# A change to a kernel

A Trainium2 kernel in raw Bass. Each change is traced through the code before it is run; then its result is given, and at the end why.

## The inputs

From the reference program:

~~~python
D_MODEL = 2048
BATCH = 1
SEQ = 256
DEPTH = 1
DEC_BATCH = 8
DEC_SEQ = 4
PAST_LEN = 1024
PAGE_SIZE = 128
HEAD_DIM = 64
D_MIX = D_MODEL
D_ATT = D_MIX // 4
D_SSD = D_MIX // 2
D_LRU = D_MIX - D_ATT - D_SSD
H_ATT = D_ATT // HEAD_DIM
H_SSD = D_SSD // HEAD_DIM
SSD_GROUPS = 2
SSD_STATE = 128
SSD_CHUNK = 128
CONV_W = 4
SSD_CONV_DIM = D_SSD + 2 * SSD_GROUPS * SSD_STATE
LRU_BLOCKS = D_LRU // HEAD_DIM
LRU_BW = D_LRU // LRU_BLOCKS
LRU_C = 8.0
D_FF = ((8 * D_MODEL // 3 + 127) // 128) * 128
Q_BLOCK = 128
RMS_EPS = 1e-6
IN_SIZES = (D_ATT, D_ATT, D_ATT, H_ATT, D_SSD, SSD_CONV_DIM, H_SSD, D_LRU, D_LRU)
N_IN = sum(IN_SIZES)
kernel_name = "hymba_fox_ssd_rglru_macaron_step"
F32 = jnp.float32
~~~

The reference program's inputs, by name, type and shape:

~~~text
x_prompt: float32 [1, 256, 2048]
x_sample: float32 [8, 4, 2048]
cache_k: float32 [1, 80, 128, 8, 64]
cache_v: float32 [1, 80, 128, 8, 64]
cache_logf: float32 [1, 80, 128, 8]
page_table: int32 [8, 8]
state_ssd: float32 [1, 8, 16, 64, 128]
state_ssd_conv: float32 [1, 8, 3, 1536]
state_lru: float32 [1, 8, 512]
state_lru_conv: float32 [1, 8, 3, 512]
ffn1_norm: float32 [1, 2048]
ffn1_w_gate: float32 [1, 2048, 5504]
ffn1_w_up: float32 [1, 2048, 5504]
ffn1_w_down: float32 [1, 5504, 2048]
mix_norm: float32 [1, 2048]
w_in: float32 [1, 2048, 5144]
fox_b_f: float32 [1, 8]
ssd_conv_w: float32 [1, 4, 1536]
ssd_conv_b: float32 [1, 1536]
ssd_dt_bias: float32 [1, 16]
ssd_a_log: float32 [1, 16]
ssd_d: float32 [1, 16]
ssd_norm: float32 [1, 1024]
lru_conv_w: float32 [1, 4, 512]
lru_conv_b: float32 [1, 512]
lru_w_a: float32 [1, 8, 64, 64]
lru_b_a: float32 [1, 512]
lru_w_x: float32 [1, 8, 64, 64]
lru_b_x: float32 [1, 512]
lru_lambda: float32 [1, 512]
w_out: float32 [1, 2048, 2048]
ffn2_norm: float32 [1, 2048]
ffn2_w_gate: float32 [1, 2048, 5504]
ffn2_w_up: float32 [1, 2048, 5504]
ffn2_w_down: float32 [1, 5504, 2048]
final_norm: float32 [2048]
~~~

## The kernel

This version passes the check below. Parts that the changes do not touch are left out, as marked.

~~~python
from contextlib import ExitStack
import numpy as np
import concourse.bass as bass
from concourse import mybir
F32 = mybir.dt.float32
F32R = mybir.dt.float32r
I32 = mybir.dt.int32
ACT = mybir.ActivationFunctionType
ALU = mybir.AluOpType
AX = mybir.AxisListType
P = 128
D = 2048
KT = D // P
NP_, ND, NT = 256, 8, 4
# ... lines 15 to 51 left out
def build(nc, I, O):
    ctx = ExitStack()
    sems = {}
    def sem(name):
        if name not in sems:
            sems[name] = ctx.enter_context(nc.semaphore(name))
        return sems[name]
# ... lines 59 to 171 left out
    h0t = over("gT", "h0t", [P, 2, 512])
    sst = over("gT", "sst", [P, 2, 512])
    ys = over("raw", "ys", [P, 512])
    xw = over("uT", "xw", [P, DSSD], F32R)
    bsp = over("ctmp", "bsp", [P, 256], F32R)
    lrs = over("lwa", "lrs", [P, 512])
    gsq = over("cbm", "gsq", [P, 2, NS])
    fin.at += 4 * KT * N
    yT = Plan(nc, AT["xn_hi"], AT["xn_lo"])("yT", [P, KT, N])
    ynat = fin("ynat", [P, 3, D])
    spare = over("sq", "spare", [P, 512])
    bank = [ctx.enter_context(nc.psum_tensor(f"bank{i}", [P, 512], F32)) for i in range(8)]
    X_BANK = (bank[1:5], bank[6:8] + bank[0:2])
    STAT = 7
    seg, at = {}, 0
    for f in range(2):
        for g, n in enumerate(GROUPS):
            for what, m in (("up", 2 * n), ("down", KT)):
                seg[what, f, g] = at
                at += m
        if f == 0 and MIX:
            seg["in"], seg["out"] = at, at + IN_TILES
            at += IN_TILES + OUT_TILES
    FF0 = {(f, g): f * FT + sum(GROUPS[:g]) for f in range(2) for g in range(3)}
    XA0 = {(f, g): (f * 3 + g) * KT + f * MIX * OUT_TILES for f in range(2) for g in range(3)}
    XO0 = 3 * KT
    NORM = {"ffn1": (0, 0, 0), "mix": (1, XO0, 1), "ffn2": (1 + MIX, XA0[1, 0], 2), "final": (2 + MIX, XA0[1, 2] + KT, 3)}
    FN = [NORM["ffn1"][0], NORM["ffn2"][0]]
    def cols(w, k0, nk, c0, width=P):
        rows = w.rearrange("(k p) c -> p k c", p=P)
        return rows[:, k0:k0 + nk, bass.ds(c0, width)]
    def tile_ap(buf, slot, nk):
        return buf[:, slot, 0:nk * P]
    WG = [I["ffn1_w_gate"][0], I["ffn2_w_gate"][0]]
    WU = [I["ffn1_w_up"][0], I["ffn2_w_up"][0]]
    WD = [I["ffn1_w_down"][0], I["ffn2_w_down"][0]]
    IN0, OUT0 = seg["in"], seg["out"]
    T_Q, T_K, T_V, T_X, T_U, T_G, T_Z = 1, 5, 9, 13, 25, 29, 33
    IN_COL = [O_F] + [o + P * j for o, c in ((O_Q, 4), (O_K, 4), (O_V, 4), (O_XBC, 12), (O_U, 4), (O_G, 4), (O_Z, 8))
                      for j in range(c)]
    x_save = nc.dram_tensor("x_save", [P, KT, N], F32, kind="Internal").ap()
    suf_d = nc.dram_tensor("suf_d", [ND, H_ATT, PAST], F32, kind="Internal").ap()
    SC, CS, WDC = 0, 1, 2
    SR = slice(32, 48)
    SQ = [slice(NS * r, NS * (r + 1)) for r in range(4)]
    def sampled(ap):
        return ap.rearrange("p (b t) -> p b t", t=NT)
    def strided(ap, at, *dims):
        return bass.AP(ap.tensor, ap.offset + at, [list(ap.ap[0])] + [list(d) for d in dims])
    def windows(ap, at):
        return strided(ap, at, (HC + NT, ND), (1, NT))
    STEPS = [("in", 0), ("in", 1), ("in", 2), ("gates", 0), ("in", 3), ("gates", 1), ("in", 4), ("series",), ("in", 5)]
    STEPS += [("gates", 2), ("in", 6), ("turn_gates",), ("in", 7), ("lam",), ("in", 8), ("suffix",)]
    STEPS += [("in", t) for t in range(9, T_X + 1)] + [("turn_kv",)]
    tiles = iter(range(T_X + 1, IN_TILES))
    def tile():
        return [("in", next(tiles))]
    for n in range(H_ATT + 2):
        STEPS += [("prompt", n)] + [("keys", n)] * (n < PAGES) + [("keys_end", 0)] * (n == PAGES) + [("max", 0)] * (n > PAGES) + tile()
    STEPS += [("probs", 0)]
    for n in range(PAGES):
        STEPS += [("values", n)] + [("scale", 0)] * (n == PAGES - 1) + [("keys", PAGES + n)] + tile()
    STEPS += [("merge_heads", 0), ("keys_end", 1)] + tile() + [("max", 1)] + tile() + [("probs", 1)]
    for what, pages in (("lru_gates", (8, 9)), ("lru_decay", (10,)), ("lru_scan", (11, 12)), ("lru_out", (13,))):
        values = [("values", n) for n in pages]
        STEPS += values + ([(what,)] + tile() if what == "lru_gates" else tile() + [(what,)])
    STEPS += [("values", 14), ("values", 15), ("scale", 1)] + tile() + [("merge_heads", 1)]
    heads = iter(range(H_SSD + 2))
    def ssd(n):
        return [("ssd", next(heads)) for _ in range(n)]
    STEPS += [("turn_x", b) for b in range(3)] + [("scores",), ("hist", 0), ("hist", 1)] + tile()
    STEPS += [("hist", 2), ("hist", 3), ("mask_b",)] + ssd(2) + tile()
    STEPS += [("merge", 0)] + ssd(2) + [("in", IN_TILES)]
    outs = iter(range(KT))
    units = iter(range(2 * ND + 1))
    def out(n=1):
        return [("out", next(outs)) for _ in range(n)]
    NORM0 = {10: [("ys_scale", 0)], 11: [("ys_turn", 0), ("silu_z",)], 12: [("mean", 0)]}
    for n, h in enumerate(heads):
        j, odd = h // 2 - 2, h % 2
# ... lines 252 to 262 stand in the diff
        names = {"suffix": [("later",)], "turn_gates": [("nat",), ("dec",)],
                 "turn_kv": [(x, b) for b in range(3) for x in "kv"],
                 "keys": [("kt", u) for u in range(4 * i, 4 * i + 4)] if what == "keys" else [],
                 "probs": [("pt", i, q) for q in range(3)], "merge_heads": [("heads", i)],
                 "lru_gates": [(x, c) for c in range(4) for x in ("r", "i")],
                 "hist": [("hist", i)], "lru_out": [("lru_state",)],
                 "turn_x": [("x", i, 0), ("x", i, 1), ("b", i)], "scores": [("cb", 0), ("cb", 1)],
                 "state": [("state", i)], "ys_turn": [("ys", i)], "mean": [("mean", i)]}.get(what, [])
        if what == "prompt":
            names = [("sc", i)] * (i < H_ATT) + [("p", i - 1)] * (1 <= i <= H_ATT) \
                + [("pv", (i - 3) // 2)] * (i >= 3 and i % 2)
        if what == "ssd":
            names = [("acs", i)] * (i < H_SSD) + [("y", (i - 3) // 2)] * (i >= 3 and i % 2)
        if what == "unit":
            names = ([("ht", i)] if i < 2 * ND else []) + ([("up", i - 1)] if i else [])
        for name in names:
            JOB[name] = len(JOB)
    SIDE, side_jobs, side_last = {}, [0, 0, 0, 0], [-4, -3, -2, -1]
    for name, j in JOB.items():
        banks = range(3 if j < JOB["x", 0, 0] else 4)
        r = min(banks, key=lambda q: side_last[q])
        SIDE[name] = r, side_jobs[r]
        side_jobs[r], side_last[r] = side_jobs[r] + 1, j
    def page_of(u):
        return (u // 32 * 4 + u % 4) * PAGES + u % 32 // 4
    def key_slot(n, r):
        if r < 2:
            return kts[:, r, :]
        return kvn[:, r - 2, 0:512] if n else vpages[:, r, :]
    def value_home(slot):
        if slot < 2 * VRING:
            return vpages[:, slot, :]
        return kvn[:, slot - 2 * VRING, 512:] if slot < 10 else kvn[:, 2, 0:512] if slot == 10 else spare[:]
    value_last, VALUE = {}, []
    for u in range(8 * PAGES):
        young = [s for s in range(12) if s not in value_last and (s < VRING or s >= 2 * VRING or u >= 36)]
        slot = young[0] if young else min(value_last, key=value_last.get)
        VALUE.append((slot, value_last.get(slot)))
        value_last[slot] = u
    def in_bank(t):
        return bank[t % 2 if t else 4]
    def side(*name):
        r = SIDE[name][0]
        return bank[5 + r if r < 3 else 4]
    def claim(pe, *name):
        r, before = SIDE[name]
        if before:
            pe.wait_ge(sem(f"side_read{r}"), before)
        return side(*name)
    def side_done(*name):
        return sem(f"side_done{SIDE[name][0]}")
    def side_read(*name):
        return sem(f"side_read{SIDE[name][0]}")
    def take(eng, *name):
        eng.wait_ge(side_done(*name), SIDE[name][1] + 1)
        return side(*name)
    def copied(eng, *name):
        eng.wait_ge(side_read(*name), SIDE[name][1] + 1)
    def load_page(eng, page_to, slot, name, u):
        at = page_of(u)
        page = eng.value_load(pid[0:1, at:at + 1], min_val=0, max_val=POOLP - 1)
        eng.dma_start(page_to, I[name][0].rearrange("n s h d -> (n s) (h d)")[bass.ds(page * PAGE, PAGE), :])\
            .then_inc(sem(f"{name}_loaded{slot}"), 16)
    def h0_of(name, u):
        t = I[name] if name in I else O[name]
        return t[0, 4 * (u % 2):4 * (u % 2) + 4, u // 2 * 2:u // 2 * 2 + 2].rearrange("b e p n -> (e p) b n")
    def masked_b(g, half):
        return bexp[:, 2 * g + half, 1536:2048].rearrange("p (b n) -> p b n", b=4)
    UP1, HI_EARLY, LO_EARLY = seg["up", 1, 0], 5, 6
    HALF = KT * P // 2
    def quarter_of(buf, slot, n):
        return buf[:, slot, n * HALF // 2:(n + 1) * HALF // 2]
    def half_of(buf, slot, late):
        return buf[:, slot, late * HALF:(late + 1) * HALF]
    PARAM_ROWS = ((R_CW, I["ssd_conv_w"][0].rearrange("w (c p) -> (w c) p", p=P)),
            (R_CB, I["ssd_conv_b"][0].rearrange("(c p) -> c p", p=P)),
            (R_LW, I["lru_conv_w"][0].rearrange("w (c p) -> (w c) p", p=P)),
            (R_LB, I["lru_conv_b"][0].rearrange("(c p) -> c p", p=P)),
            (R_BA, I["lru_b_a"][0].rearrange("(c p) -> c p", p=P)),
            (R_BX, I["lru_b_x"][0].rearrange("(c p) -> c p", p=P)),
# ... lines 343 to 357 left out
    def decay_x(eng, b):
        xv = xsn[:, b, :].rearrange("p (h c) -> p h c", c=HD)
        eng.tensor_tensor(xv, xv, spread(nat[:, b, 96 + 32:96 + 48], HD), ALU.mult).then_inc(sem("x_decayed"), 1)
# ... lines 361 to 368 left out
    def _(sp):
# ... lines 370 to 392 left out
        for f in range(2):
# ... lines 394 to 420 left out
            if f == 0 and MIX:
# ... lines 422 to 442 left out
                def value_page_free(u):
# ... lines 444 to 450 left out
                    elif slot >= 2 * VRING:
                        sp.wait_ge(sem("kv_stored"), 16 * 7)
                        take(sp, "pv", H_ATT // 2 - 1)
# ... lines 454 to 460 left out
                for step in STEPS:
                    what, i = step[0], step[-1]
                    if what == "in" and i < IN_TILES:
                        load_mix(i + AHEAD)
                        if i == T_X + 1:
                            for u in range(4):
                                take(sp, "kt", u)
# ... lines 468 to 496 left out
                    elif what == "unit" and i:
# ... lines 498 to 522 left out
    def _(pool):
# ... lines 524 to 585 left out
                           pattern=[[-PAGES, ND], [-1, PAGES]], channel_multiplier=1).then_inc(sem("later_step"), 1)
        pool.wait_ge(sem("masks_step"), 1)
        for g in range(2):
            mv = sampled(masks[:, g, :])
            pool.affine_select(out=mv, in_=mv, compare_op=ALU.is_ge, fill=0.0, base=P * g, pattern=[[-32, ND], [0, NT]],
                               channel_multiplier=1).then_inc(sem("masks_step"), 1)
        pool.wait_ge(sem("masks_step"), 3)
        for g in range(2):
            mv = sampled(masks[:, g, :])
            pool.affine_select(out=mv, in_=mv, compare_op=ALU.is_ge, fill=0.0, base=31 - P * g,
                               pattern=[[32, ND], [0, NT]], channel_multiplier=-1).then_inc(sem("masks_step"), 1)
        pool.dma_start(pid[:], I["page_table"].rearrange("b g -> (b g)").unsqueeze(0)).then_inc(sem("pid_loaded"), 16)
        for r0 in (0, 64):
            pool.dma_start(col[r0:r0 + H_ATT, 1:2], I["fox_b_f"][0].unsqueeze(1)).then_inc(sem("small_loaded"), 16)
        pool.dma_start(col[SR, 1:2], I["ssd_dt_bias"][0].unsqueeze(1)).then_inc(sem("small_loaded"), 16)
        pool.dma_start(col[SR, 2:3], I["ssd_a_log"][0].unsqueeze(1)).then_inc(sem("small_loaded"), 16)
        d = I["ssd_d"]
        for e in range(2):
            half = slice(e * HD, (e + 1) * HD)
            pool.dma_start(dcol[half, :].unsqueeze(2), bass.AP(d.tensor, d.offset + e, [[0, HD], [2, H_SSD // 2], [1, 1]]),
                           allow_slow_non_contiguous=True)\
                .then_inc(sem("small_loaded"), 16)
            for w, name in ((lwa, "lru_w_a"), (lwx, "lru_w_x")):
                pool.dma_start(w[half, :, half], I[name][0].rearrange("(c e) i j -> e i c j", e=2)[e])\
                    .then_inc(sem("small_loaded"), 16)
        pool.wait_ge(sem("pid_loaded"), 16)
        lf_pages = I["cache_logf"][0].rearrange("n s h -> n (s h)")
        for i in range(ND * PAGES):
            page = pool.value_load(pid[0:1, i:i + 1], min_val=0, max_val=POOLP - 1)
            pool.dma_start(lfp[i:i + 1].rearrange("p s h -> p (s h)"), lf_pages[bass.ds(page, 1), :])\
                .then_inc(sem("lf_loaded"), 16)
        sums(1)
        pool.dma_start(x_save, xT[:]).then_inc(sem("x_saved"), 16)
        pool.wait_ge(sem("x_saved"), 16)
        pool.wait_ge(sem("xn_ready"), 2 * KT)
        pool.memset(qblk[:], 0.0)
        pool.memset(maskp[:], 0.0).then_inc(sem("maskp_step"), 1)
        pool.wait_ge(sem("maskp_step"), 1)
        for c in (0, 2):
            pool.affine_select(out=maskp[:, c * P:(c + 1) * P], in_=maskp[:, c * P:(c + 1) * P], compare_op=ALU.is_ge,
                               fill=-BIG, base=0, pattern=[[-1, P]], channel_multiplier=1).then_inc(sem("maskp_step"), 1)
        KO, VO = [O["k_prompt"][0, 0], O["k_sample"][0]], [O["v_prompt"][0, 0], O["v_sample"][0]]
        for step in STEPS:
            what, i = step[0], step[-1]
            if what == "suffix":
                pool.wait_ge(sem("sfx_ready"), 1)
                for b in range(ND):
                    pool.dma_start(suf_d[b].rearrange("h (g s) -> g h s", g=PAGES), sfx[b * PAGES:(b + 1) * PAGES, :, 1:])\
                        .then_inc(sem("suf_stored"), 16)
            elif what == "turn_gates":
                pool.wait_ge(sem("nat_ready"), 1)
                for b in range(2):
                    pool.dma_start(O["logf_prompt"][0, 0, toks(b), :], lfo[:, b, :]).then_inc(sem("kv_stored"), 16)
                pool.dma_start(O["logf_sample"][0].rearrange("b t h -> (b t) h"), lfo[0:NS, 2, :]).then_inc(sem("kv_stored"), 16)
            elif what == "turn_kv":
                for x in "kv":
                    for b in range(3):
                        copied(pool, x, b)
                for o, (po, so) in enumerate((KO, VO)):
                    pool.dma_start(po.rearrange("(b s) h d -> s b (h d)", s=P), kvn[:, 0:2, o * 512:(o + 1) * 512])\
                        .then_inc(sem("kv_stored"), 16)
                    pool.dma_start(so.rearrange("b t h d -> (b t) (h d)"), kvn[0:NS, 2, o * 512:(o + 1) * 512])\
                        .then_inc(sem("kv_stored"), 16)
            elif what == "keys":
                g = i // 8
                if i % 8 == 0:
                    pool.wait_ge(sem("suf_stored"), 16 * ND)
                    if g:
                        pool.wait_ge(sem("scores_read"), g)
                    for q in range(4):
                        src = suf_d[4 * g + q]
                        pool.dma_start(bias[32 * q:32 * (q + 1), :],
                                       bass.AP(src.tensor, src.offset, [[PAST, H_ATT], [0, NT], [1, PAST]]))\
                            .then_inc(sem("bias_loaded"), 16)
            elif what == "mask_b":
                pool.wait_ge(sem("bmask_ready"), 1)
                copied(pool, "b", 2)
                pool.wait_ge(sem("lo_done"), IN0 + IN_TILES)
                for g in range(2):
                    for half in range(2):
# ... lines 666 to 674 stand in the diff
                hb = h0[:, u % 4, :].rearrange("p (b n) -> p b n", b=4)
                pool.tensor_tensor(hb, hb, spread(dec[:, u // 2, 4 * (u % 2):4 * (u % 2) + 4], ST), ALU.mult)\
                    .then_inc(sem("h0_decayed"), 1)
            elif what == "sum_prompt" and i % 4:
                pool.wait_ge(sem("y_squared"), i + 1)
                if i % 4 > 1:
                    pool.wait_ge(sem("prompt_summed"), i // 4 * 3 + i % 4 - 1)
                s = zT[:, i // 4 * 4, 0:NP_]
                pool.tensor_tensor(s, s, zT[:, i, 0:NP_], ALU.add).then_inc(sem("prompt_summed"), 1)
            elif what == "lru_out":
                copied(pool, "lru_state")
                pool.dma_start(O["lru_state_prompt"][0], lrs[0:1, :]).then_inc(sem("lru_stored"), 16)
                pool.dma_start(O["lru_state_sample"][0], lrs[1:1 + ND, :]).then_inc(sem("lru_stored"), 16)
            elif what == "state":
                copied(pool, "state", i)
                pool.dma_start(O["ssd_state_prompt"][0, 0, 8 * i:8 * i + 8].rearrange("(j e) p n -> (e p) j n", e=2),
                               sst[:, i, :].rearrange("q (j n) -> q j n", j=4)).then_inc(sem("state_stored"), 16)
            elif what == "ssd" and 1 <= i <= H_SSD:
                h = i - 1
                pool.wait_ge(sem("lseg_exp"), h + 1)
                if h == 0:
                    copied(pool, "cb", 1)
                if h >= 3:
                    take(pool, "y", (h - 3) // 2)
                for n, cs in ((P, slice(0, 3 * P)), (NS, slice(3 * P, SEGW))):
                    m = pool.tensor_tensor(seg_slot(h)[0:n, cs], lseg[0:n, h % 2, cs], cbm[0:n, h // 8, cs], ALU.mult)
                m.then_inc(sem("mseg_ready"), 1)
        sums(2)
        sum_square(3, 0)
        sum_rest(3, 1, 1)
        with pool.Fori(1, KT // 2 - 1) as it:
            sum_rest(3, it * 2, 0)
            sum_rest(3, it * 2 + 1, 1)
        sum_rest(3, KT - 2, 0)
    @block.tensor
    def _(pe):
        def keep_clock(n):
            for _ in range(n):
                pe.matmul(bank[5][:, 256:384], ones[:], ones[:], start=True, stop=True)
        pe.wait_ge(sem("const_ready"), 1)
        keep_clock(11)
        pe.wait_ge(sem("const_ready"), 2)
        for b in range(2):
            for kg in range(4):
                if kg == 0:
                    pe.wait_ge(sem(f"x_loaded{b}"), 16)
                if b and kg == 3:
                    pe.wait_ge(sem("x_kept"), 1)
                for k in range(4):
                    m = pe.transpose(X_BANK[b][kg][:, k * P:(k + 1) * P], xnat[:, b, (4 * kg + k) * P:(4 * kg + k + 1) * P],
                                     ident[:])
                m.then_inc(sem("x_turned"), 1)
                if kg % 2:
                    keep_clock(1)
        pe.wait_ge(sem("gains_loaded"), 4 * 16)
        pe.wait_ge(sem("x_kept"), 2)
        pe.transpose(bank[3][0:P, 0:64], gnat[:], ident[0:64, 0:64]).then_inc(sem("gains_turned"), 1)
        pe.wait_ge(sem("x_loaded2"), 16)
        pe.wait_ge(sem("x_kept2"), 1)
        for k in range(KT):
            m = pe.transpose(bank[2][:, k * NS:(k + 1) * NS], xnat[0:NS, 2, k * P:(k + 1) * P], ident[0:NS, 0:NS])
        m.then_inc(sem("x_turned"), 1)
        keep_clock(4)
        def turn_histories():
            pe.wait_ge(sem("params_loaded"), 8 * 16)
            pe.wait_ge(sem("x_kept"), 5)
            pe.transpose(bank[6][0:P, 0:NPAR], pnat[:], ident[0:NPAR, 0:NPAR])
            pe.wait_ge(sem("hist_loaded"), 48)
            pe.wait_ge(sem("x_kept2"), 2)
            for c in range(16):
                pe.transpose(bank[4][:, c * 24:(c + 1) * 24], histn[:, c * P:(c + 1) * P], ident[0:24, 0:24])
            for c in range(4):
                pe.transpose(bank[4][:, 384 + c * ND:384 + (c + 1) * ND], h0n[:, c * P:(c + 1) * P], ident[0:ND, 0:ND])
            pe.wait_ge(sem("tables_ready"), 1)
            pe.wait_ge(sem("fold_ready"), 1)
            for r in range(4):
                m = pe.matmul(bank[4][32 * r:32 * r + 32, 416:420], tris[0:NS, :], fold[:], start=True, stop=True)
            m.then_inc(sem("hist_turned"), 1)
        def stat(n):
            pe.wait_ge(sem("summed"), (n + 1) * KT)
# ... lines 755 to 813 left out
        def mix_tensor():
# ... lines 815 to 898 left out
            for step in STEPS:
# ... lines 900 to 1054 left out
                elif what == "state":
                    to = claim(pe, "state", i)
# ... lines 1057 to 1062 left out
                    m.then_inc(side_done("state", i), 1)
                elif what == "unit":
# ... lines 1065 to 1084 left out
                elif what == "ys_turn":
# ... lines 1086 to 1090 left out
                elif what == "mean":
                    to = claim(pe, "mean", i)
# ... lines 1093 to 1095 left out
                    pe.matmul(to[:, NP_:N], ones[:], gsq[:, i, :], start=True, stop=True).then_inc(side_done("mean", i), 1)
# ... lines 1097 to 1165 left out
    def _(act):
# ... lines 1167 to 1213 left out
        def root(n):
# ... lines 1215 to 1234 left out
        def mix_scalar():
# ... lines 1236 to 1246 left out
            for step in STEPS:
                what, i = step[0], step[-1]
                if what == "in":
                    hi_mix(i + 1)
                    if i == 1:
                        root(1)
# ... lines 1253 to 1274 left out
                elif what == "turn_kv":
                    for b in range(3):
                        src = take(act, "v", b)
                        act.copy(kvn[0:rows_of(b), b, 512:], src[0:rows_of(b), :]).then_inc(side_read("v", b), 1)
                elif what == "prompt":
                    if i == 0:
                        for u in range(2):
                            act.copy(key_slot(0, u), take(act, "kt", u)[:, :]).then_inc(side_read("kt", u), 1)
# ... lines 1283 to 1289 left out
                    if 1 <= i <= H_ATT:
                        h = i - 1
                        src = take(act, "p", h)
                        if h >= 2:
                            take(act, "pv", h // 2 - 1)
                        act.copy(pts[:, h % 2 * 384:(h % 2 + 1) * 384], src[:, 0:384]).then_inc(side_read("p", h), 1)
                elif what == "keys":
                    if i == 0:
                        act.wait_ge(sem("pid_loaded"), 16)
                    for u in range(4 * i, 4 * i + 4):
                        if u >= 2:
                            src = take(act, "kt", u)
# ... lines 1302 to 1312 left out
                elif what == "probs":
                    for q in range(3):
                        src = take(act, "pt", i, q)
                        if q == 0:
                            if i:
                                act.wait_ge(sem("sample_pv"), i)
                            else:
                                take(act, "pv", H_ATT // 2 - 1)
# ... lines 1321 to 1325 left out
                elif what == "lru_gates":
                    for c in range(4):
                        for x, to, r0 in (("r", lru_r, R_BA), ("i", lru_i, R_BX)):
                            src = take(act, x, c)
# ... lines 1330 to 1342 left out
                elif what == "hist":
                    src = take(act, "hist", i)
# ... lines 1345 to 1350 left out
                elif what == "turn_x":
                    src = take(act, "b", i)
# ... lines 1353 to 1368 left out
                elif what == "ssd":
                    if i in RELU_HEADS:
                        src = take(act, "acs", i)
# ... lines 1372 to 1385 left out
                elif what == "state":
                    src = take(act, "state", i)
                    act.wait_ge(sem("h0t_used"), 2 * ND)
                    act.copy(sst[:, i, :], src[:, :]).then_inc(side_read("state", i), 1)
                elif what == "unit" and i < 2 * ND:
                    src = take(act, "ht", i)
# ... lines 1392 to 1394 left out
                elif what == "gate_prompt":
                    act.wait_ge(sem("gated_y"), i + 1)
                    act.activation(zT[:, i, 0:NP_], xsT[:, i, 0:NP_], ACT.Square).then_inc(sem("y_squared"), 1)
                elif what == "ys_turn":
# ... lines 1399 to 1404 left out
                elif (what, i) in (("root_words", 0), ("mean", 1)):
                    copied(act, "mean", i)
                    act.activation(grs[:, 1, :], grs[:, 0, :], ACT.Ln).then_inc(sem("groot_step"), 1)
                    act.wait_ge(sem("groot_step"), 2 * i + 1)
                    act.activation(grs[:, 1, :], grs[:, 1, :], ACT.Exp, scale=-0.5).then_inc(sem("groot_step"), 1)
                elif what == "round":
                    g, half = step[1:]
                    j = 4 * g + 2 * half
                    if j == 0:
                        act.wait_ge(sem("mseg_ready"), H_SSD)
                        take(act, "y", 7)
# ... lines 1416 to 1418 left out
                    act.wait_ge(sem("yn_done"), j // 2 + 1)
# ... lines 1420 to 1433 left out
        for f in range(2):
            if f:
                mix_scalar()
            if f == 0:
# ... lines 1438 to 1458 left out
                root(0)
                hi(0, 0, 4, KT)
            else:
# ... lines 1462 to 1466 left out
                root(FN[f])
# ... lines 1468 to 1504 left out
    def _(dve):
# ... lines 1506 to 1529 left out
        def root(n, w=N):
# ... lines 1531 to 1618 left out
                instruction.then_inc(sem("chain"), 1)
                self.n += 1
                dve.wait_ge(sem("chain"), self.n)
        chain = Chain()
# ... lines 1623 to 1657 left out
        def mix_vector():
# ... lines 1659 to 1724 left out
            for step in STEPS:
                what, i = step[0], step[-1]
                if what == "in":
                    if i == 1:
                        lo_mix(2)
                        root(1)
# ... lines 1731 to 1734 left out
                elif what == "suffix":
# ... lines 1736 to 1738 left out
                    src = take(dve, "later")
# ... lines 1740 to 1780 left out
                elif what == "turn_gates":
                    src = take(dve, "nat")
# ... lines 1783 to 1792 left out
                    src = take(dve, "dec")
                    dve.tensor_copy(dec[:].rearrange("p j b -> p (j b)"), src[:, 0:64]).then_inc(side_read("dec"), 1)
                elif what == "turn_kv":
                    for b in range(3):
                        src = take(dve, "k", b)
                        dve.tensor_copy(kvn[0:rows_of(b), b, 0:512], src[0:rows_of(b), :]).then_inc(side_read("k", b), 1)
                elif what == "prompt":
                    if i < H_ATT:
                        src = take(dve, "sc", i)
# ... lines 1802 to 1818 left out
                    if i >= 3 and i % 2:
                        j = (i - 3) // 2
                        src = take(dve, "pv", j)
# ... lines 1822 to 1856 left out
                elif what == "merge_heads":
                    src = take(dve, "heads", i)
                    for e in range(2):
                        half = slice(e * HD, (e + 1) * HD)
                        m = dve.tensor_copy(strided(attT[half], NP_ + 16 * i, (N, 4), (NT, 4), (1, NT)),
                                            strided(src[half, :], NT * e, (P + 2 * NT, 4), (32, 4), (1, NT)))
                    m.then_inc(side_read("heads", i), 1)
                elif what == "lru_decay":
                    copied(dve, "i", 3)
                    copied(dve, "i", 2)
                    dve.tensor_tensor(lru_i[:], lru_i[:], uT[:], ALU.mult).then_inc(sem("lru_step"), 1)
                    dve.wait_ge(sem("lru_decayed"), 2)
                    dve.wait_ge(sem("lru_step"), 1)
                    for c in range(4):
                        a2 = ctmp[:, 0:N]
                        chain(dve.tensor_tensor(a2, lru_r[:, c, :], lru_r[:, c, :], ALU.mult))
                        dve.scalar_tensor_tensor(out=uT[:, c, :], in0=a2, scalar=1.0, in1=uT[:, c, :], op0=ALU.add,
                                                 op1=ALU.mult).then_inc(sem("lru_square"), 1)
                        dve.wait_ge(sem("lru_square"), c + 1)
                elif what == "lru_scan":
                    dve.wait_ge(sem("lru_root"), 1)
                    chain(dve.tensor_tensor(lru_i[:], lru_i[:], uT[:], ALU.mult))
                    for c in range(4):
                        dve.tensor_tensor_scan(lru_r[:, c, 0:NP_], lru_r[:, c, 0:NP_], lru_i[:, c, 0:NP_], 0.0,
                                               ALU.mult, ALU.add)
                    prev = h0T[:]
                    for t in range(NT):
                        b, h = (strided(x[:], NP_ + t, (N, 4), (NT, ND)) for x in (lru_i, lru_r))
                        chain(dve.tensor_tensor(h, h, prev, ALU.mult))
                        chain(dve.tensor_tensor(h, h, b, ALU.add))
                        prev = h
                    dve.tensor_copy(lst[:, :, 0:1], lru_r[:, :, NP_ - 1:NP_])
                    dve.tensor_copy(lst[:, :, 1:], prev).then_inc(sem("lst_ready"), 1)
                elif what == "lru_out":
                    src = take(dve, "lru_state")
                    copied(dve, "i", 3)
                    dve.tensor_copy(lrs[0:1 + ND, :], src[0:1 + ND, :]).then_inc(side_read("lru_state"), 1)
                    dve.wait_ge(sem("g_ready"), 1)
                    dve.tensor_tensor(gT[:], gT[:], lru_r[:], ALU.mult).then_inc(sem("lru_done"), 1)
                elif what == "turn_x":
                    n = P
                    if i == 2:
                        dve.wait_ge(sem("dt_decayed"), 2)
                    for half in range(2):
                        src = take(dve, "x", i, half)
                        dve.tensor_tensor(xsn[0:n, i, half * 512:(half + 1) * 512].rearrange("p (h c) -> p h c", c=HD),
                                          src[0:n, :].rearrange("p (h c) -> p h c", c=HD),
                                          spread(nat[0:n, i, 32 + 8 * half:40 + 8 * half], HD), ALU.mult)\
                            .then_inc(side_read("x", i, half), 1)
                    if i == 2:
                        split_samples(take(dve, "b", i))
                elif what == "scores":
                    dve.tensor_copy(strided(cpad[:], 0, (ND * NS, 2), (NS + NT, ND), (1, NT)),
                                    strided(xsT[:, 10, :], NP_, (N, 2), (NT, ND), (1, NT)))
                    for g in range(2):
                        src = take(dve, "cb", g)
                        dve.tensor_tensor(cbm[:, g, 0:3 * P], src[:, 0:3 * P], tri[:], ALU.mult)
                        dve.tensor_tensor(cbm[0:NS, g, 3 * P:], src[0:NS, 3 * P:SEGW], tris[0:NS, :], ALU.mult)\
                            .then_inc(side_read("cb", g), 1)
                elif what == "merge":
                    dve.wait_ge(sem("m_rounded"), 1)
                    dve.tensor_tensor(xn_lo[:, 0:4, :], attT[:], xn_hi[:, 0:4, :].bitcast(F32), ALU.subtract)\
                        .then_inc(sem("merged"), 4)
                    dve.wait_ge(sem("m_rounded"), 2)
                    dve.tensor_tensor(xn_lo[:, 12:16, :], gT[:], xn_hi[:, 12:16, :].bitcast(F32), ALU.subtract)\
                        .then_inc(sem("merged"), 4)
                elif what == "ssd":
                    if i < H_SSD and i not in RELU_HEADS:
                        src = take(dve, "acs", i)
                        if i >= 2:
                            dve.wait_ge(sem("mseg_ready"), i - 1)
                        for cs, kb, q in PAIRS:
                            n = rows_of(kb)
                            m = dve.tensor_scalar(lseg[0:n, i % 2, cs], src[0:n, q], nat[0:n, kb, 48 + 32 + i:48 + 33 + i], 0.0,
                                                  ALU.subtract, ALU.min)
                        m.then_inc(side_read("acs", i), 1)
                    if i >= 3 and i % 2:
                        j = (i - 3) // 2
                        src = take(dve, "y", j)
                        dve.scalar_tensor_tensor(out=xsT[:, j, :], in0=xsT[:, j, :], scalar=dcol[:, j:j + 1],
                                                 in1=src[:, 0:N], op0=ALU.mult, op1=ALU.add).then_inc(side_read("y", j), 1)
                elif what == "out":
                    if i:
# ... lines 1940 to 1947 stand in the diff
                        src = take(dve, "up", u)
                        dve.wait_ge(sem("h0_decayed"), u + 1)
                        if u >= 2:
                            dve.wait_ge(sem(f"snew_stored{u % 2}"), 16 * (u // 2))
                        m = dve.tensor_tensor(snew[:, u % 2, :], h0[:, u % 4, :], src[:, :], ALU.add)
                        m.then_inc(side_read("up", u), 1)
                elif what == "ys_scale":
                    dve.wait_ge(sem("h0t_used"), ND * (i + 1))
                    dve.tensor_tensor(ys[:].rearrange("p (h c) -> p h c", c=HD),
                                      bank[2 + i][:, :].rearrange("p (h c) -> p h c", c=HD),
                                      spread(nat_e[:, 32 + 8 * i:40 + 8 * i], HD), ALU.mult).then_inc(sem("ys_ready"), 1)
                elif what == "ys_turn":
                    part = xsT[:, 4 * i:4 * i + 4, NP_:N]
                    src = take(dve, "ys", i)
                    copied(dve, "y", 4 * i + 3)
                    dve.tensor_tensor(part, part, src[:, 0:4 * NS].rearrange("p (j t) -> p j t", t=NS), ALU.add)\
                        .then_inc(side_read("ys", i), 1)
                    copied(dve, "ys", i)
                    dve.tensor_tensor(part, part, zT[:, 4 * i:4 * i + 4, NP_:N], ALU.mult).then_inc(sem("gated_s"), 1)
                    dve.wait_ge(sem("s_squared"), i + 1)
                    dve.tensor_reduce(gsq[:, i, :], zT[:, 4 * i:4 * i + 4, NP_:N].rearrange("p j t -> p t j"), AX.X, ALU.add)\
                        .then_inc(sem("gsq_ready"), 1)
                elif what == "gate_prompt":
                    if i in (0, 4, 6):
                        dve.wait_ge(sem("z_silu"), {0: 1, 4: 2, 6: 3}[i])
                    copied(dve, "y", i)
                    dve.tensor_tensor(xsT[:, i, 0:NP_], xsT[:, i, 0:NP_], zT[:, i, 0:NP_], ALU.mult)\
                        .then_inc(sem("gated_y"), 1)
                elif what == "mean":
                    dve.wait_ge(sem("lru_stored"), 32)
                    src = take(dve, "mean", i)
                    dve.tensor_scalar(grs[:, 0, :], src[:, 0:N], 1.0 / 512, EPS, ALU.mult, ALU.add).then_inc(side_read("mean", i), 1)
# ... lines 1980 to 1985 stand in the diff
                elif what == "norm":
                    g, half = step[1:]
                    for j in range(4 * g + 2 * half, 4 * g + 2 * half + 2):
                        m = dve.scalar_tensor_tensor(out=zT[:, j, :], in0=xsT[:, j, :],
                                                     scalar=params[:, R_NRM + j:R_NRM + j + 1], in1=grs[:, 2, :],
                                                     op0=ALU.mult, op1=ALU.mult)
                    m.then_inc(sem("yn_done"), 1)
                elif what == "round":
                    g, half = step[1:]
                    j = 4 * g + 2 * half
                    dve.wait_ge(sem("m_rounded"), 3 + j // 2)
                    dve.tensor_tensor(m_lo[:, j:j + 2, :], zT[:, j:j + 2, :], m_hi[:, j:j + 2, :].bitcast(F32),
                                      ALU.subtract).then_inc(sem("merged"), 2)
            out_add(KT - 1, 0)
            for j in range(1, 4):
                lo(OUT0, 0, KT + j, 8)
                out_add(j - 1, 1)
                if j >= 2:
                    split_x(2, j - 2)
            with dve.Fori(1, KT // 4) as it:
                for j in range(4):
                    lo(OUT0 + KT, it * 4, j, 8)
                    add_x(OUT0 + KT - 1 + j + it * 4, j % 2, 0, it * 4 + (XO0 + j), it * 4 + (j - 1), 1.0)
                    split_x(2, it * 4 + (j - 2))
            lo_half(0, 0)
            for q in range(2):
                dve.wait_ge(sem(f"snew_stored{q}"), 16 * ND)
        for f in range(2):
            if f == 0:
                lo_quarter(0, 0)
                dve.wait_ge(sem("x_kept2"), 4)
                dve.wait_ge(sem("x_kept"), 5)
                dve.wait_ge(sem("gains_kept"), 1)
                for q in range(4):
                    for k in range(4 * q, 4 * q + 4):
                        split_x(0, k)
                    if q == 0:
                        lo_quarter(0, 1)
                    if q < 2:
                        lo_quarter(1, q)
                    if q in (1, 2):
                        lo_part(q - 1, 1)
                lo_part(2, 0)
                lo_part(3, 0)
                lo_part(2, 1)
                root_mean(0, 3)
                lo_part(3, 1)
                root_end(0, 3)
                for b in range(3):
                    rows = rows_of(b)
                    dve.tensor_scalar(root_diag(b), ident[0:rows, 0:rows], rs[0:rows, 2, b:b + 1], None,
                                      ALU.mult).then_inc(sem("summed"), SQ_INC[b])
                dve.wait_ge(sem("stat_ready"), 1)
                dve.tensor_copy(rs[:, 2, :], bank[STAT][:, 0:N]).then_inc(sem("rs_spread"), 1)
                dve.wait_ge(sem("rs_spread"), 1)
            else:
                mix_vector()
            for g, n in enumerate(GROUPS):
                base, ff0, xa0 = seg["up", f, g], FF0[f, g], XA0[f, g]
                for m in range(3):
                    i = base + 2 * m
                    if f and g == 0 and m == 0:
                        lo_half(0, 1)
                    elif base == 0:
                        if m == 1:
                            lo(base, 0, 4, KT)
                    elif g or m != 1:
                        lo(base, 0, 2 * m, KT)
                    if m:
                        gate(i - 1, (i - 1) % 4, ff0 + m - 1, (ff0 + m - 1) % 2, m - 1)
                    elif g:
                        add_x(i - 1, (i - 1) % 4, 0, xa0 - KT if xa0 - KT > 0 else None, KT - 1, 0.5)
                    elif f:
                        out_add(KT - 1, 1)
                        split_x(2, KT - 2)
                        split_x(2, KT - 1)
                    if f and g == 0 and m == 0:
                        lo_half(1, 0)
                        lo_half(1, 1)
                    elif base or m == 2:
# ... lines 2066 to 2104 left out
        root(3, 3)
# ... lines 2106 to 2133 left out
    I = {k: nc.dram_tensor(k, a.shape, mybir.dt.from_np(a.dtype), kind="ExternalInput").ap() for k, a in arrays.items()}
# ... lines 2135 to 2138 left out
~~~

## The check

Each version is built for the chip and then run in the instruction-level simulator with its race detector on. The run must end, and the outputs must be finite and agree with the reference within bounds. A version can fail by a data race, a semaphore race, a deadlock, NaN or inf, wrong values, a read of memory that it has not written, or a refusal by the build. The simulator fills memory that was never written with NaN and refuses most reads of bytes that still belong to an earlier tile. The race detector takes semaphore waits and drains, with what follows from them, as order. Queue order serves between TensorE's matmuls and transposes, except in the row-tile case below; on another engine it does not order a compute instruction's write after an earlier compute instruction's read, whatever the distance. It also counts as data races, when nothing orders them, two engines on one PSUM bank and 32-partition quadrant, reads included; two matmuls from different row tiles of one tiling mode into one bank and quadrant; and two Pool instructions in which different Q7 cores both read or both write the same 16 partitions, the cores being counted from each operand's start partition. A wait on an engine's compute instruction covers its earlier compute instructions. Most reads of SBUF or PSUM bytes last written under another tensor's name are refused, padding included.

## Change 1, to the kernel above

~~~diff
--- before.py
+++ after.py
@@ -252,11 +252,13 @@
         STEPS += [("ssd", h)] + ([("unit", next(units))] if n >= 2 else []) + [("sum_prompt" if odd else "gate_prompt", j)]
         STEPS += out() if n < 2 or n % 3 != 1 else []
         STEPS += NORM0.get(n, [])
-    STEPS += [("unit", next(units)), ("root_words", 0), ("gate_prompt", 7)] + out() + [("root", 0)]
-    STEPS += [("unit", next(units)), ("sum_prompt", 7), ("norm", 0, 0), ("unit", next(units)), ("norm", 0, 1)] + out()
-    STEPS += [("unit", u) for u in units] + [("decay_x", 0), ("ys_scale", 1)] + out()
-    STEPS += [("ys_turn", 1), ("round", 0, 0), ("decay_x", 1), ("round", 0, 1)] + out() + [("mean", 1), ("state", 0)] + out()
-    STEPS += [("root", 1), ("norm", 1, 0), ("state", 1)] + out() + [("norm", 1, 1), ("round", 1, 0), ("round", 1, 1)]
+    STEPS += [("unit", next(units)), ("root_words", 0), ("gate_prompt", 7)] + out()
+    STEPS += [("unit", next(units)), ("sum_prompt", 7), ("unit", next(units))] + out() + [("root", 0)]
+    STEPS += [("unit", u) for u in units] + [("ys_scale", 1)] + out()
+    STEPS += [("decay_x", 0), ("ys_turn", 1), ("decay_x", 1)] + out()
+    STEPS += [("mean", 1), ("state", 0), ("norm", 0, 0), ("norm", 0, 1)] + out()
+    STEPS += [("root", 1), ("norm", 1, 0), ("round", 0, 0), ("round", 0, 1), ("state", 1)] + out()
+    STEPS += [("round", 1, 0), ("norm", 1, 1), ("round", 1, 1)]
     JOB = {}
     for step in STEPS:
         what, i = step[0], step[-1]
@@ -666,9 +668,6 @@
                         pool.tensor_tensor(masked_b(g, half), copies(bsp[:, g * ST:(g + 1) * ST].bitcast(F32), 4),
                                            spread(bmask[:, 4 * half:4 * half + 4], ST), ALU.mult)\
                             .then_inc(sem("bexp_ready"), 1)
-            elif what == "decay_x" and i == 0:
-                take(pool, "y", 7)
-                decay_x(pool, 0)
             elif what == "unit" and i < 2 * ND:
                 u = i
                 take(pool, "ht", u)
@@ -1940,8 +1939,7 @@
                         out_add(i - 1, 0)
                         lo_mix(IN_TILES + i + 1)
                 elif what == "decay_x":
-                    if i:
-                        decay_x(dve, i)
+                    decay_x(dve, i)
                 elif what == "unit":
                     if i:
                         u = i - 1
@@ -1980,6 +1978,8 @@
                 elif what == "root":
                     v, y, z = (grs[:, c, :] for c in range(3))
                     dve.wait_ge(sem("groot_step"), 2 * i + 2)
+                    if i:
+                        dve.wait_ge(sem("yn_done"), 2)
                     chain(dve.tensor_tensor(z, y, y, ALU.mult))
                     chain(dve.scalar_tensor_tensor(out=z, in0=z, scalar=-0.5, in1=v, op0=ALU.mult, op1=ALU.mult))
                     chain(dve.scalar_tensor_tensor(out=z, in0=z, scalar=1.5, in1=y, op0=ALU.add, op1=ALU.mult))
~~~

### Trace

1. The diff, hunk by hunk.
 - STEPS tail: ("root",0) moves past three single `unit` steps. ("norm",0,*) moves from before `ys_scale 1` to after ("mean",1),("state",0). ("round",0,*) moves after ("norm",1,0). ("round",1,0) now precedes ("norm",1,1). `decay_x 0` moves after `ys_scale 1`. `out` steps shift.
 - Pool loop: the branch `take(pool, "y", 7)` plus `decay_x(pool, 0)` is removed. Buffers xsn and nat, semaphore x_decayed.
 - DVE loop: `decay_x(dve, i)` runs for i=0 as well as i=1.
 - DVE `root`: for i=1 a new `dve.wait_ge(sem("yn_done"), 2)` precedes the chain writing grs[:,2,:].

2. Counts in the tail. The old lines hold `out()` 1+1+1+2+1 = 6 times, the new ones 1+1+1+1+1+1 = 6. `units` is drained by three `next` calls plus the comprehension in both. norm, round, root, mean, state, decay_x, ys_scale and ys_turn each keep the same set. No iterator runs out and no job is lost.

3. Do the side banks change? JOB is filled in STEPS order from named steps only, which in the tail are `unit`, `ys_turn`, `mean`, `state`. Old tail: units, ys 1, mean 1, state 0, state 1. New tail: units, ys 1, mean 1, state 0, state 1. The names `norm`, `round`, `root`, `out`, `decay_x` have no entry. SIDE, its banks and its counts are identical, so every claim/take value stands.

4. decay_x 0 on DVE: is the removed wait on y 7 still needed? It kept xsn[:,0,:] from being overwritten while PE reads it. DVE at ("ssd",17) computes j = (17-3)//2 = 7 and runs `take(dve, "y", 7)`; heads run over range(18), so that step exists, well before the tail. That wait covers PE's earlier instructions. The old decay_x 1 on DVE already stood on that same wait. xsn[:,0] was written by DVE in turn_x; PE consumed it before y 7, which orders write before the new read-modify-write. nat[:,0,128:144] is read through the same expression used for b=1. Its writing lines are left out; DVE waits dt_decayed 2 at turn_x 2, and the operand is the same kind as nat[:,1].

5. x_decayed: formerly one increment from Pool and one from DVE, now two from DVE in order. The waiting line (near PE's `state`) is left out. With two engines incrementing, the only unambiguous wait was on 2, and DVE reaches 2 before ("mean",1), hence before state 0. Pool's own later steps are `state` (waiting `copied(pool,"state",i)`), sums(2) and the `sum_square(3, 0)` and `sum_rest(3, ...)` behind it, whose inputs come through PE's later products; nothing printed there leans on Pool's lost y 7 wait.

6. root 0 later. It waits groot_step 2, raised by ACT at ("root_words",0), which is earlier in STEPS. It reads grs 0 and 1 and writes grs 2. The next writer of grs[:,0] is DVE mean 1; the writer of grs[:,1] is ACT at (mean,1) after `copied(act,"mean",1)`. Each op in root goes through `chain`, whose wait finishes it before DVE issues mean 1, and ACT follows mean 1's increment. Both overwrites are ordered after root 0's reads.

7. norm 0 after mean 1: does something overwrite its inputs? norm 0 reads xsT 0..3, params and grs[:,2]. mean 1 touches grs[:,0], ACT touches grs[:,1]. grs[:,2] is next written by root 1. Here two DVE instructions meet: norm's reads and root 1's first `tensor_tensor(z, y, y)`, and queue order does not order that write. Previously DVE's round 0 (m_rounded 3 and 4, which ACT gives after yn_done 1 and 2) stood between them. Now round 0 is after root 1. The new wait yn_done >= 2 sits before the chain; norm 0,0 raises 1 and norm 0,1 raises 2, each on its last instruction. Only two increments are possible at that point, so the wait is unambiguous and closes the hazard.

8. norm 0's writes of zT[:,0..3,:]. Earlier readers: Pool sum_prompt 1..3, PE mean 0, DVE gsq reduce 0. PE mean 0 follows prompt_summed and gsq_ready, and DVE took mean 0, then root 0. All are behind. PE's mean 1 concerns zT slot 4 and gsq 1, different bytes. norm 1 likewise stands behind mean 1 through groot_step 4.

9. Rounds: ACT waits `yn_done, j // 2 + 1`. In the new DVE order yn_done is 1, 2 (norm 0), 3 (norm 1,0), then round 0,0 needs 1, round 0,1 needs 2, round 1,0 with j=4 needs 3, norm 1,1 raises 4, round 1,1 with j=6 needs 4. Each is available before DVE blocks on m_rounded 3, 4, 5, 6. No cycle appears.

10. Could round 1,0 writing m_hi/m_lo 4..5 destroy what norm 1,1 still reads? The layout of m_hi and m_lo is left out. Of norm's increments, in the old order ACT's round 1,0 also waited only yn_done 3, so its m_hi write was already unordered with norm 1,1 (the fourth increment); m_lo followed only m_rounded 5, likewise unordered with that read. A shared byte would have been a race in the passing version. Round 0's m_hi/m_lo 0..3 was written before norm 1 read xsT 4..7 there, so that overlap is excluded by values.

11. State against round: old round 0 preceded state 0, so m_lo 0..3 cannot cover state's operands; running it later is no new overlap for state 0, and for state 1 the order round 0 then state 1 holds as before. Round 1 follows both states in both versions.

12. Deadlock over the mixed order: ACT goes mean 1, state 0, out, round 0, state 1. State 0 needs PE, which needs x_decayed from DVE before mean 1. DVE root 1 needs ACT's mean 1 Exp, earlier than state 0. DVE round 0 needs ACT round 0, which needs norm 0, besides `mseg_ready` and y 7 from the `ssd` steps. `out` steps wait on tiles prepared in earlier `out` steps, or, for DVE's `lo_mix`, by ACT in the same one, in the same list for each engine. Every printed wait in the tail points to an earlier step, or to the same step on an engine that does not wait back for anything behind it.

13. Legality: decay_x on DVE is a tensor_tensor with SBUF operands starting at partition 0; the Trainium skill's VectorE page warns only when two SBUF inputs start in different quadrants, which is not so here.

14. Weighing: the riskiest new access is root 1 overwriting grs[:,2] behind norm 0, closed by `dve.wait_ge(sem("yn_done"), 2)`. The next is decay_x 0 on DVE, closed by the y 7 take at ssd 17. Remaining doubt lies in left-out lines of round and state. The forecast is a pass.

Verdict before the run: it passes the check (chance of passing: 88 in 100).

### Result

The version passed the check.

## Why change 1 passed

A near version failed with a data race:

~~~text
RaceCondition: Single-core race (core 0)
WRITE(grs_139) without proper synchronization with prior op READ(grs_139) which is DVE instruction #994, but this WRITE is only synchronized with DVE instructions through #990.
[cut]
~~~

From that version to this one:

~~~diff
--- before.py
+++ after.py
@@ -1979,4 +1979,6 @@
                     v, y, z = (grs[:, c, :] for c in range(3))
                     dve.wait_ge(sem("groot_step"), 2 * i + 2)
+                    if i:
+                        dve.wait_ge(sem("yn_done"), 2)
                     chain(dve.tensor_tensor(z, y, y, ALU.mult))
                     chain(dve.scalar_tensor_tensor(out=z, in0=z, scalar=-0.5, in1=v, op0=ALU.mult, op1=ALU.mult))
~~~

The place most easily broken is `grs[:, 2, :]`. The four instructions of norm 0 read it as `in1=grs[:, 2, :]`, and root 1 begins by writing it: `chain(dve.tensor_tensor(z, y, y, ALU.mult))`.

Before the change, norm 0 stood ahead of `("mean", 1)`. Root 1's wait on `groot_step` reaching 4 follows ACT, which follows DVE's mean 1, and the check lets a wait cover an engine's earlier instructions. Norm 0 was therefore covered, and the round 0 waits on `m_rounded` gave a second cover.

The change puts norm 0 after mean 1, and round 0 after root 1, so both covers go. `dve.wait_ge(sem("yn_done"), 2)` replaces them: norm 0,0 raises 1, norm 0,1 raises 2, and norm 1 comes later.

The near version lacks only that wait. Its message names a write of `grs_139` synchronized through DVE #990 against a read by DVE #994. Likely #990 is mean 1 and #994 the last norm 0 instruction, since norm 0 has four. The deciding rule comes from the check's text: outside TensorE, queue order does not order a compute instruction's write after an earlier compute instruction's read.

The trace in hindsight. The forecast was right. Step 7 decided it; it names round 0 as the old cover and omits that `groot_step` through mean 1 also covered norm 0.

Step 1, "past three single `unit` steps": `("root", 0)` moves past two. Step 4, "well before the tail": `("ssd", 17)` is in the loop's last pass, with only a `unit` and a `sum_prompt` step between it and the tail; it still precedes `decay_x 0`. Step 8's list of earlier readers omits DVE's `gate_prompt` 0 to 3 and `ys_turn` 0, which also read zT 0..3 before mean 0. Step 13, "warns only when two SBUF inputs start in different quadrants": the VectorE page also warns that DRAIN does not make a same-engine read-after-write safe.

Left-out lines carry step 5 (the wait on `x_decayed`), step 8 (what PE reads for mean 1), step 10 ("also waited only yn_done 3"; ACT's round is partly omitted), step 11 (state's operands) and step 12 (PE's state and `out`). The simulator pass settles those doubts for this version under the check; the chip was not run.

To carry over. When steps on one engine are reordered, recheck each write after an earlier read of a reused scratch slice: a wait through another engine covers only instructions up to and including the one that engine waited for.
